# A change to a kernel

A Trainium2 kernel in Tile. Each change is traced through the code before it is run; then its result is given, and at the end why.

## The inputs

From the reference program:

~~~python
D_MODEL = 1024
BATCH = 1
SEQ = 512
DEPTH = 2
N_A_LAYERS = DEPTH // 2
N_B_LAYERS = DEPTH - N_A_LAYERS
CHUNK = 128
A_WIDTH = D_MODEL
A_GROUPS = 8
A_GROUP_DIM = A_WIDTH // A_GROUPS
HEAD_DIM = 64
N_Q_HEADS = D_MODEL // HEAD_DIM
N_KV_HEADS = 4
GQA_GROUP = N_Q_HEADS // N_KV_HEADS
WINDOW = 128
BLOCK = 128
D_FF = 2816
CONV_WIDTH = 3
PLE_DIM = 256
EPS = 1e-6
kernel_name = "yoco_gmlp_swa_sink_hybrid"
_drawn_inputs = setup_inputs
def setup_inputs(seed: int = 0) -> dict:
    key = jax.random.key(seed)
    ks = jax.random.split(key, 26)
    f32 = jnp.float32
    def nrm(k, shape, scale):
        return jax.random.normal(k, shape, f32) * scale
    def gain(k, shape):
        return 1.0 + 0.02 * jax.random.normal(k, shape, f32)
    d = D_MODEL
    return {
        "x": nrm(ks[0], (BATCH, SEQ, d), 1.0),
        "p": nrm(ks[1], (DEPTH, BATCH, SEQ, PLE_DIM), 1.0),
        "norm_mix": gain(ks[2], (DEPTH, d)),
        "norm_ffn": gain(ks[3], (DEPTH, d)),
        "norm_ple": gain(ks[4], (DEPTH, d)),
        "norm_kv": gain(ks[5], (d,)),
        "norm_final": gain(ks[6], (d,)),
        "a_w_in": nrm(ks[7], (N_A_LAYERS, d, 2 * A_WIDTH), d ** -0.5),
        "a_norm_v": gain(ks[8], (N_A_LAYERS, A_WIDTH)),
        "a_w_s": nrm(ks[9], (N_A_LAYERS, A_GROUPS, CHUNK, CHUNK), CHUNK ** -0.5),
        "a_b_s": 1.0 + nrm(ks[10], (N_A_LAYERS, A_GROUPS, CHUNK), 0.02),
        "a_w_out": nrm(ks[11], (N_A_LAYERS, A_WIDTH, d), A_WIDTH ** -0.5),
        "w_kv": nrm(ks[12], (d, 2 * N_KV_HEADS * HEAD_DIM), d ** -0.5),
        "b_w_q": nrm(ks[13], (N_B_LAYERS, d, N_Q_HEADS * HEAD_DIM), d ** -0.5),
        "b_sinks": nrm(ks[14], (N_B_LAYERS, N_Q_HEADS), 0.5),
        "b_w_o": nrm(ks[15], (N_B_LAYERS, N_Q_HEADS * HEAD_DIM, d), (N_Q_HEADS * HEAD_DIM) ** -0.5),
        "f_w_up": nrm(ks[16], (DEPTH, d, 2 * D_FF), d ** -0.5),
        "f_conv_w": nrm(ks[17], (DEPTH, CONV_WIDTH, 2 * D_FF), CONV_WIDTH ** -0.5),
        "f_conv_b": nrm(ks[18], (DEPTH, 2 * D_FF), 0.01),
        "f_w_down": nrm(ks[19], (DEPTH, D_FF, d), D_FF ** -0.5),
        "ple_w_in": nrm(ks[20], (DEPTH, PLE_DIM, d), PLE_DIM ** -0.5),
        "ple_w_gate": nrm(ks[21], (DEPTH, d, d), d ** -0.5),
        "ple_b_gate": nrm(ks[22], (DEPTH, d), 0.01),
    }
def setup_inputs(seed=0):
    import zlib
    import numpy as np
    out = dict(_drawn_inputs(seed))
    spreads = {}
    factors = {'norm_mix': 3.428,
     'norm_ffn': 3.746,
     'norm_ple': 64.0,
     'norm_kv': 8.0,
     'norm_final': 7.486,
     'a_norm_v': 7.98,
     'a_b_s': 5.419,
     'b_sinks': 22.768,
     'f_conv_b': 7.294,
     'ple_b_gate': 64.0}
    for name, (base, spread) in spreads.items():
        noise = np.random.default_rng([zlib.crc32(name.encode()), seed]).standard_normal(out[name].shape)
        drawn = base * np.exp(spread * noise) if base else spread * noise
        out[name] = __import__('jax').numpy.asarray(drawn.astype(out[name].dtype))
    for name, factor in factors.items():
        out[name] = (out[name] * factor).astype(out[name].dtype)
    return out
~~~

## The kernel

This version passes the check below.

~~~python
from contextlib import ExitStack
import concourse.bass as bass
import concourse.tile as tile
from concourse import mybir
from concourse._compat import with_exitstack
from concourse.masks import make_identity
F32 = mybir.dt.float32
F32R = mybir.dt.float32r
AF = mybir.ActivationFunctionType
ALU = mybir.AluOpType
P = 128
D = 1024
S = 512
KD = D // P
NC = S // P
FF = 2816
NJ = FF // P
PARTS = [(0, 8), (8, 15), (15, 22)]
SLOTS = 9
HEADS = 16
HD = 64
GROUPS = 4
GQ = HEADS // GROUPS
EPS = 1e-6
FAR = 1e37
FILL = {2: (1, 0), 3: (1, 1), 5: (2, 0), 7: (2, 1), 9: (3, 0), 11: (3, 1)}
VEC = {}
_at = 0
for _name, _n in [
    ("norm_mix", 2 * KD), ("norm_ffn", 2 * KD), ("norm_ple", 2 * KD), ("norm_kv", KD),
    ("norm_final", KD), ("a_norm_v", KD), ("conv_w", 2 * 3 * 2 * NJ), ("conv_b", 2 * 2 * NJ),
    ("ple_b_gate", 2 * KD),
]:
    VEC[_name] = _at
    _at += _n
NVEC = _at
UNIT = 1024
WBUFS = 4
FIRST = [(0, 2), (2, 4), (4, 8)]
@with_exitstack
def tile_yoco(ctx: ExitStack, tc: tile.TileContext, t, out: bass.AP):
    nc = tc.nc
    const = ctx.enter_context(tc.tile_pool(name="const", bufs=1))
    hp = ctx.enter_context(tc.tile_pool(name="hp", bufs=1))
    xp = ctx.enter_context(tc.tile_pool(name="xp", bufs=1))
    ap = ctx.enter_context(tc.tile_pool(name="arena", bufs=1))
    wp = ctx.enter_context(tc.tile_pool(name="wp", bufs=1))
    mp = ctx.enter_context(tc.tile_pool(name="mp", bufs=1))
    tp = ctx.enter_context(tc.tile_pool(name="tp", bufs=2))
    mmp = ctx.enter_context(tc.tile_pool(name="mmp", bufs=8, space=bass.MemoryType.PSUM))
    def psum(name):
        return mmp.tile([P, S], F32, tag="mm", name=name)
    pieces = []
    def plan(ap_, n, cols, own=None):
        if own and len(own) > 1:
            m = n // len(own)
            cuts = [(q * m, m) for q in range(len(own))]
        else:
            m = n if n <= UNIT else (n // cols + 1) // 2 * cols
            cuts = [(0, m), (m, n - m)] if m < n else [(0, n)]
        pieces.append((ap_, n, cuts, own))
    def plan_cols(w, n_chunks, kk, cols=256, k0=0):
        for c in range(n_chunks):
            plan(w[c, :, k0 * cols : (k0 + kk) * cols], kk * cols, cols)
    def plan_ffn(l):
        for i, (j0, j1) in enumerate(PARTS):
            if i == 0:
                plan_cols(t["w_up"][l], j1, KD)
            else:
                plan_cols(t["w_up"][l, j0 + 1 : j1], j1 - j0 - 1, KD)
            if i + 1 < len(PARTS):
                plan_cols(t["w_up"][l, j1 : j1 + 1], 1, KD)
            else:
                plan(t["pT"][l], 2 * S, S, own=[(mp, "m4", "m5")])
                plan_cols(t["w_pin"][l], 2, 4)
            plan_cols(t["w_down"][l], 4, j1 - j0, k0=j0)
    for k0, k1 in FIRST:
        plan(t["w_v"][0, :, k0 * 256 : k1 * 256], (k1 - k0) * 256, 256)
    plan_cols(t["w_v"][1:], 3, KD)
    plan_cols(t["w_u"], 4, KD)
    plan_cols(t["w_out"], 4, KD)
    plan_ffn(0)
    plan_cols(t["w_gate"][0], 4, KD)
    plan_cols(t["w_kv"][0:1], 1, KD)
    plan_cols(t["w_q"][0:1], 1, KD)
    plan_cols(t["w_kv"][1:2], 1, KD)
    plan_cols(t["w_q"][1:4], 3, KD)
    plan_cols(t["w_o"], 4, KD)
    plan_ffn(1)
    plan_cols(t["w_gate"][1], 2, KD)
    free = [j % SLOTS for j in range(NJ, NJ + 8)]
    for c in range(2):
        plan(t["w_gate"][1, 2 + c], 2 * UNIT, 256,
             own=[(ap, f"ah{q}", f"al{q}") for q in free[4 * c : 4 * c + 4]])
    units = [(i, q, lo, n) for i, p in enumerate(pieces) for q, (lo, n) in enumerate(p[2])]
    raws, ready = {}, {}
    state = {"raw": 0, "unit": 0, "next": 0, "tags": [0, 1, 2], "turn": 0, "pt": 0}
    def load(upto):
        while state["raw"] < min(upto, len(pieces)):
            j = state["raw"]
            a, m = pieces[j][:2]
            tags = state["tags"]
            r = wp.tile([P, 2 * UNIT], F32, tag=f"r{tags[state['turn'] % len(tags)]}", bufs=1, name=f"wraw{j}")
            state["turn"] += 1
            nc.sync.dma_start(r[:, :m], a)
            raws[j] = r
            state["raw"] += 1
    def pump(upto):
        while state["unit"] < min(upto, len(units)):
            i, q, lo, n = units[state["unit"]]
            load(i + 1)
            u = state["unit"]
            own = pieces[i][3]
            if own:
                pool, *tags = own[q]
                wh, wl = (pool.tile([P, n], F32R, tag=tg, name=f"own{u}_{tg}") for tg in tags)
            else:
                wh = wp.tile([P, UNIT], F32R, tag="wh", bufs=WBUFS, name=f"wh{u}")
                wl = wp.tile([P, UNIT], F32R, tag="wl", bufs=WBUFS, name=f"wl{u}")
            src = raws[i][:, lo : lo + n]
            nc.scalar.copy(wh[:, :n], src)
            nc.vector.tensor_sub(wl[:, :n], src, wh[:, :n].bitcast(F32))
            ready[u] = (wh, wl, n)
            state["unit"] += 1
    def take():
        u = state["next"]
        pump(u + 1)
        state["next"] += 1
        return ready.pop(u)
    def chunk(cols, kk, ahead=WBUFS):
        pump(state["next"] + ahead)
        parts = []
        while len(parts) < kk:
            wh, wl, n = take()
            parts += [(wh, wl, j * cols) for j in range(n // cols)]
        assert len(parts) == kk
        return parts
    def mm3(ps, parts, xs, c0, n=P, first=True, last=True):
        for k, ((wh, wl, off), (xh, xl)) in enumerate(zip(parts, xs)):
            a, b = off + c0, off + c0 + n
            st = first and k == 0
            en = last and k == len(parts) - 1
            nc.tensor.matmul(ps, wh[:, a:b], xh, start=st, stop=False)
            nc.tensor.matmul(ps, wh[:, a:b], xl, start=False, stop=False)
            nc.tensor.matmul(ps, wl[:, a:b], xh, start=False, stop=en)
    def mm3t(ps, xs, parts, c0, n, tok, first=True, last=True):
        for k, ((wh, wl, off), (xh, xl)) in enumerate(zip(parts, xs)):
            a, b = off + c0, off + c0 + n
            s = slice(tok * P, (tok + 1) * P)
            st = first and k == 0
            en = last and k == len(parts) - 1
            nc.tensor.matmul(ps, xh[:, s], wh[:, a:b], start=st, stop=False)
            nc.tensor.matmul(ps, xl[:, s], wh[:, a:b], start=False, stop=False)
            nc.tensor.matmul(ps, xh[:, s], wl[:, a:b], start=False, stop=en)
    vec = const.tile([P, NVEC], F32, name="vec")
    nc.sync.dma_start(vec, t["vec"])
    def v(name, i):
        c = VEC[name] + i
        return vec[:, c : c + 1]
    h = [hp.tile([P, S], F32, tag=f"h{k}", name=f"h{k}") for k in range(KD)]
    for i, (k0, k1) in enumerate(FIRST):
        load(i + 1)
        for k in range(k0, k1):
            nc.sync.dma_start(h[k], t["xT"][k])
    ones = const.tile([P, P], F32, name="ones")
    nc.vector.memset(ones, 1.0 / D)
    eps = const.tile([P, 1], F32, name="eps")
    nc.vector.memset(eps, EPS)
    def split_scaled(src, g, hi, lo):
        nc.scalar.activation(hi, src, AF.Copy, scale=g)
        nc.vector.scalar_tensor_tensor(lo, src, g, hi.bitcast(F32), op0=ALU.mult, op1=ALU.subtract)
    def split(src, hi, lo):
        nc.scalar.copy(hi, src)
        nc.vector.tensor_sub(lo, src, hi.bitcast(F32))
    def xtiles(pool, pre, tags):
        res = []
        for k in range(KD):
            hi = pool.tile([P, S], F32R, tag=f"{tags}h{k}", name=f"{pre}h{k}")
            lo = pool.tile([P, S], F32R, tag=f"{tags}l{k}", name=f"{pre}l{k}")
            res.append((hi, lo))
        return res
    class Norm:
        def __init__(self, name, gains):
            self.name = name
            self.xs = [(xtiles(pool, f"{name}{i}", tags), g) for i, (pool, tags, g) in enumerate(gains)]
            self.acc = None
        def split(self, k, i):
            xs, g = self.xs[i]
            split_scaled(h[k], g(k), *xs[k])
        def square(self, k):
            sq = tp.tile([P, S], F32, tag="sq", name=f"{self.name}sq{k}")
            nc.scalar.activation(sq, h[k], AF.Square)
            if self.acc is None:
                self.acc = sq
            else:
                acc = tp.tile([P, S], F32, tag="acc", name=f"{self.name}acc{k}")
                nc.gpsimd.tensor_add(acc, self.acc, sq)
                self.acc = acc
        def take(self, k):
            self.split(k, 0)
            self.square(k)
        def rstd(self):
            ps = psum(f"{self.name}ms")
            nc.tensor.matmul(ps, ones, self.acc, start=True, stop=True)
            std = tp.tile([P, S], F32, tag="sq", name=f"{self.name}std")
            nc.scalar.activation(std, ps, AF.Sqrt, bias=eps)
            r = tp.tile([P, S], F32, tag="rstd", name=f"{self.name}rstd")
            nc.vector.reciprocal(r, std)
            return r
        def rstd_tok(self):
            ps = psum(f"{self.name}mst")
            for c in range(NC):
                nc.tensor.matmul(ps[:, c : c + 1], self.acc[:, c * P : (c + 1) * P], ones[:, 0:1],
                                 start=True, stop=True)
            std = tp.tile([P, NC], F32, tag="stdt", bufs=1, name=f"{self.name}stdt")
            nc.scalar.activation(std, ps[:, :NC], AF.Sqrt, bias=eps)
            r = tp.tile([P, NC], F32, tag="rstdt", bufs=1, name=f"{self.name}rstdt")
            nc.vector.reciprocal(r, std)
            return r
    def slope(hd):
        return 2.0 ** (-8.0 * (hd + 1) / HEADS)
    def gain(name, l=0):
        return lambda k: v(name, l * KD + k)
    def dense_add(xs, kk, norm, take_next=True):
        for c in range(4):
            parts = chunk(256, kk)
            for j in range(2):
                m = 2 * c + j
                ps = psum(f"d{m}")
                mm3(ps, parts, xs, j * P)
                nc.vector.tensor_add(h[m], h[m], ps)
                if norm is not None:
                    norm.take(m)
    def ffn(l, norm, nxt):
        xs = norm.xs[0][0]
        rstds = []
        def up(j):
            parts = chunk(256, KD)
            cs = []
            for s in range(2):
                ps = psum(f"up{j}_{s}")
                mm3(ps, parts, xs, s * P)
                if not rstds:
                    rstds.append(norm.rstd())
                hs = tp.tile([P, S], F32, tag="hs", name=f"hs{j}_{s}")
                nc.vector.tensor_mul(hs, ps, rstds[0])
                col = s * NJ + j
                cw = [v("conv_w", (l * 3 + i) * 2 * NJ + col) for i in range(3)]
                c = tp.tile([P, S], F32, tag=f"c{s}", name=f"c{j}_{s}")
                nc.scalar.activation(c, hs, AF.Identity, bias=v("conv_b", l * 2 * NJ + col), scale=cw[2])
                nc.vector.scalar_tensor_tensor(c[:, 1:], hs[:, : S - 1], cw[1], c[:, 1:], op0=ALU.mult, op1=ALU.add)
                nc.vector.scalar_tensor_tensor(c[:, 2:], hs[:, : S - 2], cw[0], c[:, 2:], op0=ALU.mult, op1=ALU.add)
                cs.append(c)
            a = tp.tile([P, S], F32, tag="sg", name=f"a{j}")
            nc.scalar.activation(a, cs[0], AF.Silu)
            nc.vector.tensor_mul(a, a, cs[1])
            hi = ap.tile([P, S], F32R, tag=f"ah{j % SLOTS}", name=f"ah{j}")
            lo = ap.tile([P, S], F32R, tag=f"al{j % SLOTS}", name=f"al{j}")
            split(a, hi, lo)
            return hi, lo
        act = [up(0)]
        pe = None
        for i, (j0, j1) in enumerate(PARTS):
            act += [up(j) for j in range(j0 + 1, j1)]
            last = j1 == NJ
            if last:
                pe = ple_in(l)
            nact = [] if last else [up(j1)]
            dense_add(act, j1 - j0, nxt if last else None)
            act = nact
        return pe
    def ple_in(l):
        pw = chunk(S, 2)
        px = [(a[:, o : o + S], b[:, o : o + S]) for a, b, o in pw]
        pe = []
        for c in range(2):
            parts = chunk(256, 4)
            for q in range(2):
                pq = mp.tile([P, 2, S], F32, tag=f"m{2 * c + q}", name=f"pe{c}_{q}")
                for j in range(2):
                    ps = psum(f"pin{c}_{q}_{j}")
                    mm3(ps, parts[2 * q : 2 * q + 2], px, j * P)
                    nc.scalar.copy(pq[:, j, :], ps)
                    pe.append(pq[:, j, :])
        return pe
    def ple(l, norm, nxt, pe):
        xs = norm.xs[0][0]
        rstd = None
        for c in range(4):
            parts = chunk(256, KD)
            for j in range(2):
                m = 2 * c + j
                ps = psum(f"gate{m}")
                mm3(ps, parts, xs, j * P)
                if rstd is None:
                    rstd = norm.rstd()
                z = tp.tile([P, S], F32, tag="hs", name=f"z{m}")
                nc.vector.tensor_mul(z, ps, rstd)
                sg = tp.tile([P, S], F32, tag="sg", name=f"gs{m}")
                nc.scalar.activation(sg, z, AF.Sigmoid, bias=v("ple_b_gate", l * KD + m))
                nc.vector.tensor_mul(sg, sg, pe[m])
                nc.vector.tensor_add(h[m], h[m], sg)
                nxt.take(m)
    n0 = Norm("n0", [(xp, "x", gain("norm_mix", 0))])
    xs = n0.xs[0][0]
    vps = [psum(f"v0_{c}") for c in range(NC)]
    for k0, k1 in FIRST:
        parts = chunk(256, k1 - k0, ahead=1)
        for k in range(k0, k1):
            n0.split(k, 0)
        for k in range(k0, k1):
            for c in range(NC):
                mm3t(vps[c][:, :256], xs[k : k + 1], parts[k - k0 : k - k0 + 1], 0, 256, c, k == 0, k == KD - 1)
    for k in range(KD):
        n0.square(k)
    ident = const.tile([P, P], F32, name="ident")
    make_identity(nc, ident)
    far = const.tile([P, 2 * P], F32, name="far")
    nc.gpsimd.iota(far, pattern=[[1, 2 * P]], base=-P, channel_multiplier=-1,
                   allow_small_or_imprecise_dtypes=True)
    nc.gpsimd.affine_select(out=far, in_=far, pattern=[[-1, 2 * P]], compare_op=ALU.is_ge,
                            fill=-FAR, base=P, channel_multiplier=1)
    nc.gpsimd.affine_select(out=far, in_=far, pattern=[[1, 2 * P]], compare_op=ALU.is_ge,
                            fill=-FAR, base=-1, channel_multiplier=-1)
    qscale = const.tile([P, KD], F32, name="qscale")
    for hd in range(HEADS):
        nc.gpsimd.memset(qscale[hd % 2 * HD : (hd % 2 + 1) * HD, hd // 2 : hd // 2 + 1], 1.0 / (8.0 * slope(hd)))
    wsT = mp.tile([P, 8, P], F32, tag="m4", name="wsT")
    nc.scalar.dma_start(wsT, t["wsT"])
    bS = mp.tile([P, 8, P], F32, tag="m5", name="bS")
    nc.scalar.dma_start(bS.rearrange("p a b -> p (a b)"), t["b_s"].partition_broadcast(P))
    sink = const.tile([P, HEADS], F32, name="sink")
    nc.scalar.dma_start(sink, t["sinks"].partition_broadcast(P))
    nc.gpsimd.affine_select(out=wsT, in_=wsT, pattern=[[0, 8], [1, P]], compare_op=ALU.is_ge,
                            fill=0.0, base=0, channel_multiplier=-1)
    rt = n0.rstd_tok()
    zv = [mp.tile([P, D], F32, tag=f"m{c}", name=f"zv{c}") for c in range(NC)]
    ssv = const.tile([P, NC, 4], F32, name="ssv")
    rstd = None
    for q in range(4):
        if q:
            parts = chunk(256, KD)
        for c in range(NC):
            if q:
                ps = psum(f"v{q}_{c}")
                mm3t(ps[:, :256], xs, parts, 0, 256, c)
            else:
                ps = vps[c]
            z = zv[c][:, q * 256 : (q + 1) * 256]
            nc.scalar.activation(z, ps[:, :256], AF.Gelu_apprx_tanh, scale=rt[:, c : c + 1])
            sq = tp.tile([P, S], F32, tag="sq", name=f"vsq{q}_{c}")
            nc.scalar.activation(sq[:, :256], z, AF.Square, accum_out=ssv[:, c, q : q + 1])
        if q == 0:
            rstd = n0.rstd()
    rv = const.tile([P, NC], F32, name="rv")
    nc.vector.tensor_reduce(rv, ssv, axis=mybir.AxisListType.X, op=ALU.add)
    nc.scalar.activation(rv, rv, AF.Sqrt, bias=eps, scale=1.0 / D)
    nc.vector.reciprocal(rv, rv)
    for c in range(NC):
        nc.vector.tensor_scalar_mul(zv[c], zv[c], rv[:, c : c + 1])
    us = []
    for c in range(4):
        parts = chunk(256, KD)
        for j in range(2):
            m = 2 * c + j
            ps = psum(f"u{m}")
            mm3(ps, parts, xs, j * P)
            z = tp.tile([P, S], F32, tag="hs", name=f"uz{m}")
            nc.vector.tensor_mul(z, ps, rstd)
            u = tp.tile([P, S], F32, tag="sg", name=f"u{m}")
            nc.scalar.activation(u, z, AF.Gelu_apprx_tanh)
            sp = psum(f"s{m}")
            for b in range(NC):
                nc.tensor.matmul(sp[:, b * P : (b + 1) * P], zv[b][:, m * P : (m + 1) * P], wsT[:, m, :],
                                 start=True, stop=True)
            s = tp.tile([P, S], F32, tag="c0", name=f"s{m}")
            nc.vector.scalar_tensor_tensor(
                s.rearrange("p (b t) -> p b t", b=NC), sp.rearrange("p (b t) -> p b t", b=NC), v("a_norm_v", m),
                bS[:, m : m + 1, :].to_broadcast([P, NC, P]), op0=ALU.mult, op1=ALU.add)
            nc.vector.tensor_mul(u, u, s)
            hi = ap.tile([P, S], F32R, tag=f"ah{m}", name=f"ush{m}")
            lo = ap.tile([P, S], F32R, tag=f"al{m}", name=f"usl{m}")
            split(u, hi, lo)
            us.append((hi, lo))
    nf = Norm("nf0", [(xp, "x", gain("norm_ffn", 0))])
    dense_add(us, KD, nf)
    npl = Norm("np0", [(xp, "x", gain("norm_ple", 0))])
    pe = ffn(0, nf, npl)
    nm = Norm("n1", [(ap, "a", gain("norm_kv")), (xp, "x", gain("norm_mix", 1))])
    ple(0, npl, nm, pe)
    xkv, xq = nm.xs[0][0], nm.xs[1][0]
    at = ctx.enter_context(tc.tile_pool(name="at", bufs=1))
    kh = [mp.tile([P, 2, S], F32R, tag=f"m{j}", name=f"kh{j}") for j in range(2)]
    kl = [mp.tile([P, 2, S], F32R, tag=f"m{2 + j}", name=f"kl{j}") for j in range(2)]
    sides = [slice(0, HD), slice(HD, P)]
    parts = chunk(256, KD)
    kps = []
    for j in range(2):
        ps = psum(f"k{j}")
        mm3(ps, parts, xkv, j * P)
        kps.append(ps)
        for k in range(4 * j, 4 * j + 4):
            nm.split(k, 1)
    rt = nm.rstd_tok()
    rstd = nm.rstd()
    def queries(parts, g, j):
        ps = psum(f"q{g}_{j}")
        mm3(ps, parts, xq, j * P)
        qf = tp.tile([P, S], F32, tag="sq", name=f"qf{g}_{j}")
        m = 2 * g + j
        nc.vector.scalar_tensor_tensor(qf, ps, qscale[:, m : m + 1], rstd, op0=ALU.mult, op1=ALU.mult)
        qs = []
        for e in range(2):
            q = tp.tile([P, S], F32R, tag=("hs", "sg", "c0", "c1")[2 * j + e], name=f"q{g}_{j}_{e}")
            me, it = sides[e], sides[1 - e]
            nc.scalar.copy(q[me, :], qf[me, :])
            nc.vector.tensor_sub(q[it, :], qf[me, :], q[me, :].bitcast(F32))
            qs.append(q)
        return qs
    parts = chunk(256, KD)
    state["tags"] = [0, 1]
    qs = {0: queries(parts, 0, 0)}
    for j in range(2):
        kf = tp.tile([P, S], F32, tag="acc", name=f"kf{j}")
        nc.vector.tensor_mul(kf, kps[j], rstd)
        for e in range(2):
            me = sides[e]
            for side in (me, sides[1 - e]):
                nc.scalar.copy(kh[j][side, e, :], kf[me, :])
            for side in sides:
                nc.vector.tensor_sub(kl[j][side, e, :], kf[me, :], kh[j][me, e, :].bitcast(F32))
    qs[0] += queries(parts, 0, 1)
    vt = wp.tile([P, 2, NC, 256], F32R, tag="r2", bufs=1, name="vt")
    def values(parts, c):
        ps = psum(f"vv{c}")
        mm3t(ps[:, :256], xkv, parts, 0, 256, c)
        nc.scalar.activation(vt[:, 0, c, :], ps[:, :256], AF.Copy, scale=rt[:, c : c + 1])
        nc.vector.scalar_tensor_tensor(vt[:, 1, c, :], ps[:, :256], rt[:, c : c + 1], vt[:, 0, c, :].bitcast(F32),
                                       op0=ALU.mult, op1=ALU.subtract)
    o2 = [[ap.tile([P, S], F32R, tag=f"a{x}{m}", name=f"o{x}{m}") for x in "hl"] for m in range(KD)]
    steps = [(g, n) for g in range(GROUPS) for n in range(NC)]
    live = {}
    def scores(i):
        g, n = steps[i]
        k0 = 0 if n else P
        nk = 2 * P - k0
        t0 = (n - 1) * P + k0
        pr = mp.tile([P, GQ, 2 * P], F32, tag=f"m{4 + i % 2}", name=f"pr{i}")
        mx = at.tile([P, GQ], F32, tag="mx", bufs=2, name=f"mx{i}")
        for e in range(GQ):
            if e % 2 == 0:
                sc = psum(f"sc{i}_{e}")
            o = sc[:, (e % 2) * 256 : (e % 2) * 256 + nk]
            q = qs[g][e][:, n * P : (n + 1) * P]
            nc.tensor.matmul(o, q, kh[g // 2][:, g % 2, t0 : t0 + nk], start=True, stop=False)
            nc.tensor.matmul(o, q, kl[g // 2][:, g % 2, t0 : t0 + nk], start=False, stop=True)
            hd = GQ * g + e
            nc.vector.tensor_tensor_reduce(out=pr[:, e, :nk], in0=far[:, k0:], in1=o, scale=slope(hd),
                                           scalar=sink[:, hd : hd + 1], op0=ALU.add, op1=ALU.max,
                                           accum_out=mx[:, e : e + 1])
        neg = at.tile([P, GQ], F32, tag="neg", bufs=2, name=f"neg{i}")
        nc.vector.tensor_scalar_mul(neg, mx, -1.0)
        sm = at.tile([P, GQ], F32, tag="sm", bufs=2, name=f"sm{i}")
        for e in range(GQ):
            nc.scalar.activation(pr[:, e, :nk], pr[:, e, :nk], AF.Exp, bias=neg[:, e : e + 1],
                                 accum_out=sm[:, e : e + 1])
        ds = at.tile([P, GQ], F32, tag="ds", bufs=2, name=f"ds{i}")
        nc.vector.tensor_add(ds, sink[:, GQ * g : GQ * (g + 1)], neg)
        nc.scalar.activation(ds, ds, AF.Exp)
        live[i] = (pr, nk, sm, ds)
    def weights(i):
        pr, nk, sm, ds = live[i]
        nc.vector.tensor_add(ds, ds, sm)
        nc.vector.reciprocal(ds, ds)
        dg = tp.tile([P, GQ, P], F32, tag="acc", name=f"dg{i}")
        for e in range(GQ):
            nc.gpsimd.tensor_scalar_mul(dg[:, e, :], ident, ds[:, e : e + 1])
        live[i] = (pr, nk, dg)
    def turn(i):
        pr, nk, dg = live[i]
        pts = []
        for b in range(nk // P):
            tr = psum(f"tr{i}_{b}")
            for e in range(GQ):
                nc.tensor.matmul(tr[:, e * P : (e + 1) * P], pr[:, e, b * P : (b + 1) * P], dg[:, e, :],
                                 start=True, stop=True)
            q = state["pt"] = (state["pt"] + 1) % 3
            pool, tag = (ap, f"{SLOTS - 1}") if q == 2 else (at, f"{q}")
            ph = pool.tile([P, S], F32R, tag=f"ah{tag}", name=f"ph{i}_{b}")
            pl = pool.tile([P, S], F32R, tag=f"al{tag}", name=f"pl{i}_{b}")
            split(tr, ph, pl)
            pts.append((ph, pl))
        live[i] = pts
    def mix(i):
        g, n = steps[i]
        pts = live.pop(i)
        ps = psum(f"pv{i}")
        for b, (ph, pl) in enumerate(pts):
            c = n - len(pts) + 1 + b
            vh, vl = (vt[:, x, c, g * HD : (g + 1) * HD] for x in range(2))
            end = b == len(pts) - 1
            nc.tensor.matmul(ps[:HD, :], vh, ph, start=b == 0, stop=False)
            nc.tensor.matmul(ps[:HD, :], vh, pl, start=False, stop=False)
            nc.tensor.matmul(ps[:HD, :], vl, ph, start=False, stop=end)
        cols = slice(n * P, (n + 1) * P)
        for e in range(GQ):
            oh, ol = o2[2 * g + e // 2]
            src = ps[:HD, e * P : (e + 1) * P]
            nc.scalar.copy(oh[sides[e % 2], cols], src)
            nc.vector.tensor_sub(ol[sides[e % 2], cols], src, oh[sides[e % 2], cols].bitcast(F32))
    box = {}
    def fill(i):
        if i < 2:
            if i == 0:
                box["v"] = chunk(256, KD)
            for c in (2 * i, 2 * i + 1):
                values(box["v"], c)
        elif i in FILL:
            g, j = FILL[i]
            if j == 0:
                box["q"] = chunk(256, KD)
                qs[g] = []
            qs[g] += queries(box["q"], g, j)
        elif 14 <= i <= 16:
            m = i - 14
            if m % 2 == 0:
                box[m // 2] = chunk(256, KD)
            ps = psum(f"o{m}")
            mm3(ps, box[m // 2][:6], o2[:6], m % 2 * P, last=False)
            box[f"o{m}"] = ps
    last = len(steps)
    for i in range(last + 2):
        if i < last:
            scores(i)
        fill(i)
        if 0 <= i - 2:
            mix(i - 2)
        if 0 <= i - 1 < last:
            turn(i - 1)
        if i < last:
            weights(i)
    state["tags"] = [0, 1, 2]
    nf = Norm("nf1", [(xp, "x", gain("norm_ffn", 1))])
    for c in range(4):
        parts = box[c] if c in box else chunk(256, KD)
        for m in (2 * c, 2 * c + 1):
            ps = box.get(f"o{m}")
            if ps is None:
                ps = psum(f"o{m}")
                mm3(ps, parts, o2, m % 2 * P)
            else:
                mm3(ps, parts[6:], o2[6:], m % 2 * P, first=False)
            nc.vector.tensor_add(h[m], h[m], ps)
            nf.take(m)
    npl = Norm("np1", [(xp, "x", gain("norm_ple", 1))])
    pe = ffn(1, nf, npl)
    xs = npl.xs[0][0]
    parts, rstd = [], None
    N = S // 2
    for hf in range(2):
        cols = slice(hf * N, (hf + 1) * N)
        xc = [(a[:, cols], b[:, cols]) for a, b in xs]
        ms, acc = None, None
        for m in range(KD):
            if hf == 0 and m % 2 == 0:
                parts.append(chunk(256, KD))
            ps = psum(f"gate{hf}_{m}")[:, :N]
            mm3(ps, parts[m // 2], xc, m % 2 * P)
            if rstd is None:
                rstd = npl.rstd()
            z = tp.tile([P, N], F32, tag="hs", name=f"z{hf}_{m}")
            nc.vector.tensor_mul(z, ps, rstd[:, cols])
            sg = tp.tile([P, N], F32, tag="sg", name=f"gs{hf}_{m}")
            nc.scalar.activation(sg, z, AF.Sigmoid, bias=v("ple_b_gate", KD + m))
            nc.vector.tensor_mul(sg, sg, pe[m][:, cols])
            nc.vector.tensor_add(h[m][:, cols], h[m][:, cols], sg)
            sq = tp.tile([P, N], F32, tag="sq", name=f"fsq{hf}_{m}")
            nc.scalar.activation(sq, h[m][:, cols], AF.Square)
            if m == 0 or m == KD - 1:
                nacc = sq
            else:
                nacc = tp.tile([P, N], F32, tag="acc", name=f"facc{hf}_{m}")
                nc.gpsimd.tensor_add(nacc, acc, sq)
            if m == KD - 1:
                ms = psum(f"fms{hf}")[:, :N]
                nc.tensor.matmul(ms, ones, acc, start=True, stop=False)
                nc.tensor.matmul(ms, ones, nacc, start=False, stop=True)
            acc = nacc
        std = tp.tile([P, N], F32, tag="c0", name=f"fstd{hf}")
        nc.scalar.activation(std, ms, AF.Sqrt, bias=eps)
        fr = tp.tile([P, N], F32, tag="c1", name=f"frstd{hf}")
        nc.vector.reciprocal(fr, std)
        for c in range(4):
            y = wp.tile([P, 2, N], F32, tag="r0" if c % 2 else "r1", bufs=1, name=f"y{hf}_{c}")
            for j in range(2):
                m = 2 * c + j
                nc.vector.scalar_tensor_tensor(y[:, j, :], h[m][:, cols], v("norm_final", m), fr,
                                               op0=ALU.mult, op1=ALU.mult)
            (nc.sync if c % 2 else nc.scalar).dma_start(
                out[2 * c : 2 * c + 2, :, cols].rearrange("k p s -> p k s"), y)
def _layout(inputs):
    import numpy as np
    a = {k: np.asarray(x) for k, x in inputs.items()}
    def rows(w):
        return w.reshape(w.shape[0] // P, P, w.shape[1]).transpose(1, 0, 2)
    def cols(w, n=256):
        r = rows(w)
        return r.reshape(P, r.shape[1], -1, n).transpose(2, 0, 1, 3).reshape(w.shape[1] // n, P, -1)
    def per_feature(x):
        return x.reshape(-1, P).T
    o = {}
    o["xT"] = a["x"][0].T.reshape(KD, P, S)
    o["pT"] = np.stack([rows(a["p"][l, 0].T) for l in range(2)])
    o["vec"] = np.concatenate(
        [per_feature(a[n]) for n in ("norm_mix", "norm_ffn", "norm_ple", "norm_kv", "norm_final", "a_norm_v",
                                     "f_conv_w", "f_conv_b", "ple_b_gate")], axis=1)
    o["wsT"] = a["a_w_s"][0].transpose(2, 0, 1)
    o["b_s"] = a["a_b_s"][0].reshape(-1)
    o["sinks"] = a["b_sinks"][0]
    o["w_u"] = cols(a["a_w_in"][0][:, :D])
    o["w_v"] = cols(a["a_w_in"][0][:, D:])
    o["w_out"] = cols(a["a_w_out"][0])
    up = []
    for l in range(2):
        w = a["f_w_up"][l]
        g, u = (rows(x).reshape(P, KD, NJ, P) for x in (w[:, :FF], w[:, FF:]))
        up.append(np.stack([g, u], axis=3).transpose(2, 0, 1, 3, 4).reshape(NJ, P, -1))
    o["w_up"] = np.stack(up)
    o["w_down"] = np.stack([cols(a["f_w_down"][l]) for l in range(2)])
    o["w_pin"] = np.stack([cols(a["ple_w_in"][l]).reshape(2, 2, P, -1).transpose(0, 2, 1, 3).reshape(2, P, -1)
                           for l in range(2)])
    o["w_gate"] = np.stack([cols(a["ple_w_gate"][l]) for l in range(2)])
    o["w_kv"] = cols(a["w_kv"])
    o["w_q"] = cols(a["b_w_q"][0])
    o["w_o"] = cols(a["b_w_o"][0])
    return {k: np.ascontiguousarray(x) for k, x in o.items()}
def kernel(**inputs):
    import numpy as np
    import concourse.bacc as bacc
    from concourse.bass_utils import run_bass_kernel_spmd
    nc = bacc.Bacc("TRN2", target_bir_lowering=False, num_devices=1)
    arrays, args = {}, {}
    for name, a in _layout(inputs).items():
        arrays[f"in_{name}"] = a
        args[name] = nc.dram_tensor(f"in_{name}", a.shape, mybir.dt.from_np(a.dtype), kind="ExternalInput").ap()
    out = nc.dram_tensor("out_0", (KD, P, S), F32, kind="ExternalOutput").ap()
    with tile.TileContext(nc) as tc:
        tile_yoco(tc, args, out)
    r = run_bass_kernel_spmd(nc, [arrays], core_ids=[0])
    y = np.asarray(r.results[0]["out_0"])
    return np.ascontiguousarray(y.reshape(D, S).T).reshape(1, S, D)
~~~

## The check

Each version is built for the chip and then run in the instruction-level simulator with its race detector on. The run must end, and the outputs must be finite and agree with the reference within bounds. A version can fail by a data race, a semaphore race, a deadlock, NaN or inf, wrong values, a read of memory that it has not written, or a refusal by the build. The simulator fills memory that was never written with NaN and refuses most reads of bytes that still belong to an earlier tile. Tile gives a tile its slot at its first write; tiles of one tag take their slots in the order in which the code first writes them, while other ready work may be reordered; a deadlock over slots is found when the kernel is built. The race detector takes semaphore waits and drains, with what follows from them, as order. Queue order serves between TensorE's matmuls and transposes, except in the row-tile case below; on another engine it does not order a compute instruction's write after an earlier compute instruction's read, whatever the distance. It also counts as data races, when nothing orders them, two engines on one PSUM bank and 32-partition quadrant, reads included; two matmuls from different row tiles of one tiling mode into one bank and quadrant; and two Pool instructions in which different Q7 cores both read or both write the same 16 partitions, the cores being counted from each operand's start partition. A wait on an engine's compute instruction covers its earlier compute instructions. Most reads of SBUF or PSUM bytes last written under another tensor's name are refused, padding included.

## Change 1, to the kernel above

~~~diff
--- before.py
+++ after.py
@@ -36,7 +36,7 @@
 NVEC = _at
 UNIT = 1024
 WBUFS = 4
-FIRST = [(0, 2), (2, 4), (4, 8)]
+FIRST = [(0, 1), (1, 2), (2, 4), (4, 8)]
 @with_exitstack
 def tile_yoco(ctx: ExitStack, tc: tile.TileContext, t, out: bass.AP):
     nc = tc.nc
@@ -163,9 +163,13 @@
         for k in range(k0, k1):
             nc.sync.dma_start(h[k], t["xT"][k])
     ones = const.tile([P, P], F32, name="ones")
-    nc.vector.memset(ones, 1.0 / D)
-    eps = const.tile([P, 1], F32, name="eps")
-    nc.vector.memset(eps, EPS)
+    nc.vector.memset(ones, 1.0)
+    mean = const.tile([P, 1], F32, name="mean")
+    nc.vector.memset(mean, 1.0 / D)
+    minus_half = const.tile([P, NC], F32, name="minus_half")
+    nc.vector.memset(minus_half, -0.5)
+    ident = const.tile([P, P], F32, name="ident")
+    make_identity(nc, ident)
     def split_scaled(src, g, hi, lo):
         nc.scalar.activation(hi, src, AF.Copy, scale=g)
         nc.vector.scalar_tensor_tensor(lo, src, g, hi.bitcast(F32), op0=ALU.mult, op1=ALU.subtract)
@@ -199,24 +203,30 @@
         def take(self, k):
             self.split(k, 0)
             self.square(k)
+        def begin(self):
+            ps = psum(f"{self.name}ms")
+            for c in range(NC):
+                nc.tensor.matmul(ps[:, c : c + 1], self.acc[:, c * P : (c + 1) * P], mean, start=True, stop=True)
+            self.rt = inv_root(ps[:, :NC], self.name)
+            return self.rt
         def rstd(self):
-            ps = psum(f"{self.name}ms")
-            nc.tensor.matmul(ps, ones, self.acc, start=True, stop=True)
-            std = tp.tile([P, S], F32, tag="sq", name=f"{self.name}std")
-            nc.scalar.activation(std, ps, AF.Sqrt, bias=eps)
             r = tp.tile([P, S], F32, tag="rstd", name=f"{self.name}rstd")
-            nc.vector.reciprocal(r, std)
+            nc.scalar.copy(r, spread(self.rt, NC, self.name))
             return r
-        def rstd_tok(self):
-            ps = psum(f"{self.name}mst")
-            for c in range(NC):
-                nc.tensor.matmul(ps[:, c : c + 1], self.acc[:, c * P : (c + 1) * P], ones[:, 0:1],
-                                 start=True, stop=True)
-            std = tp.tile([P, NC], F32, tag="stdt", bufs=1, name=f"{self.name}stdt")
-            nc.scalar.activation(std, ps[:, :NC], AF.Sqrt, bias=eps)
-            r = tp.tile([P, NC], F32, tag="rstdt", bufs=1, name=f"{self.name}rstdt")
-            nc.vector.reciprocal(r, std)
-            return r
+    def inv_root(ms, name, scale=1.0):
+        n = ms.shape[1]
+        m = const.tile([P, n], F32, tag=f"ms{n}", bufs=2, name=f"{name}m")
+        nc.vector.tensor_scalar(m, ms, scale, EPS, op0=ALU.mult, op1=ALU.add)
+        r = const.tile([P, n], F32, tag=f"rt{n}", bufs=2, name=f"{name}rt")
+        nc.gpsimd.tensor_tensor(r, m, minus_half[:, :n], op=ALU.pow)
+        return r
+    def spread(r, n, name):
+        dg = tp.tile([P, n, P], F32, tag="acc", name=f"{name}dg")
+        ps = psum(f"{name}sp")
+        for c in range(n):
+            nc.vector.tensor_scalar_mul(dg[:, c, :], ident, r[:, c : c + 1])
+            nc.tensor.matmul(ps[:, c * P : (c + 1) * P], ones, dg[:, c, :], start=True, stop=True)
+        return ps[:, : n * P]
     def slope(hd):
         return 2.0 ** (-8.0 * (hd + 1) / HEADS)
     def gain(name, l=0):
@@ -236,14 +246,16 @@
         rstds = []
         def up(j):
             parts = chunk(256, KD)
-            cs = []
+            pss, cs = [], []
             for s in range(2):
                 ps = psum(f"up{j}_{s}")
                 mm3(ps, parts, xs, s * P)
-                if not rstds:
-                    rstds.append(norm.rstd())
+                pss.append(ps)
+                if j == 0:
+                    rstds.append((norm.begin, norm.rstd)[s]())
+            for s, ps in enumerate(pss):
                 hs = tp.tile([P, S], F32, tag="hs", name=f"hs{j}_{s}")
-                nc.vector.tensor_mul(hs, ps, rstds[0])
+                nc.vector.tensor_mul(hs, ps, rstds[1])
                 col = s * NJ + j
                 cw = [v("conv_w", (l * 3 + i) * 2 * NJ + col) for i in range(3)]
                 c = tp.tile([P, S], F32, tag=f"c{s}", name=f"c{j}_{s}")
@@ -288,14 +300,17 @@
         rstd = None
         for c in range(4):
             parts = chunk(256, KD)
+            pss = []
+            for j in range(2):
+                ps = psum(f"gate{c}_{j}")
+                mm3(ps, parts, xs, j * P)
+                pss.append(ps)
+                if c == 0:
+                    rstd = (norm.begin, norm.rstd)[j]()
             for j in range(2):
                 m = 2 * c + j
-                ps = psum(f"gate{m}")
-                mm3(ps, parts, xs, j * P)
-                if rstd is None:
-                    rstd = norm.rstd()
                 z = tp.tile([P, S], F32, tag="hs", name=f"z{m}")
-                nc.vector.tensor_mul(z, ps, rstd)
+                nc.vector.tensor_mul(z, pss[j], rstd)
                 sg = tp.tile([P, S], F32, tag="sg", name=f"gs{m}")
                 nc.scalar.activation(sg, z, AF.Sigmoid, bias=v("ple_b_gate", l * KD + m))
                 nc.vector.tensor_mul(sg, sg, pe[m])
@@ -313,8 +328,12 @@
                 mm3t(vps[c][:, :256], xs[k : k + 1], parts[k - k0 : k - k0 + 1], 0, 256, c, k == 0, k == KD - 1)
     for k in range(KD):
         n0.square(k)
-    ident = const.tile([P, P], F32, name="ident")
-    make_identity(nc, ident)
+    parts = chunk(256, KD)
+    for c in range(NC):
+        ps = psum(f"v1_{c}")
+        mm3t(ps[:, :256], xs, parts, 0, 256, c)
+        vps.append(ps)
+    rt = n0.begin()
     far = const.tile([P, 2 * P], F32, name="far")
     nc.gpsimd.iota(far, pattern=[[1, 2 * P]], base=-P, channel_multiplier=-1,
                    allow_small_or_imprecise_dtypes=True)
@@ -326,36 +345,33 @@
     for hd in range(HEADS):
         nc.gpsimd.memset(qscale[hd % 2 * HD : (hd % 2 + 1) * HD, hd // 2 : hd // 2 + 1], 1.0 / (8.0 * slope(hd)))
     wsT = mp.tile([P, 8, P], F32, tag="m4", name="wsT")
-    nc.scalar.dma_start(wsT, t["wsT"])
+    nc.sync.dma_start(wsT, t["wsT"])
     bS = mp.tile([P, 8, P], F32, tag="m5", name="bS")
-    nc.scalar.dma_start(bS.rearrange("p a b -> p (a b)"), t["b_s"].partition_broadcast(P))
+    nc.sync.dma_start(bS.rearrange("p a b -> p (a b)"), t["b_s"].partition_broadcast(P))
     sink = const.tile([P, HEADS], F32, name="sink")
-    nc.scalar.dma_start(sink, t["sinks"].partition_broadcast(P))
+    nc.sync.dma_start(sink, t["sinks"].partition_broadcast(P))
     nc.gpsimd.affine_select(out=wsT, in_=wsT, pattern=[[0, 8], [1, P]], compare_op=ALU.is_ge,
                             fill=0.0, base=0, channel_multiplier=-1)
-    rt = n0.rstd_tok()
     zv = [mp.tile([P, D], F32, tag=f"m{c}", name=f"zv{c}") for c in range(NC)]
     ssv = const.tile([P, NC, 4], F32, name="ssv")
-    rstd = None
     for q in range(4):
-        if q:
+        if q >= 2:
             parts = chunk(256, KD)
         for c in range(NC):
-            if q:
+            if q >= 2:
                 ps = psum(f"v{q}_{c}")
                 mm3t(ps[:, :256], xs, parts, 0, 256, c)
             else:
-                ps = vps[c]
+                ps = vps[NC * q + c]
             z = zv[c][:, q * 256 : (q + 1) * 256]
             nc.scalar.activation(z, ps[:, :256], AF.Gelu_apprx_tanh, scale=rt[:, c : c + 1])
             sq = tp.tile([P, S], F32, tag="sq", name=f"vsq{q}_{c}")
             nc.scalar.activation(sq[:, :256], z, AF.Square, accum_out=ssv[:, c, q : q + 1])
-        if q == 0:
+        if q == 2:
             rstd = n0.rstd()
-    rv = const.tile([P, NC], F32, name="rv")
-    nc.vector.tensor_reduce(rv, ssv, axis=mybir.AxisListType.X, op=ALU.add)
-    nc.scalar.activation(rv, rv, AF.Sqrt, bias=eps, scale=1.0 / D)
-    nc.vector.reciprocal(rv, rv)
+    sv = const.tile([P, NC], F32, name="sv")
+    nc.vector.tensor_reduce(sv, ssv, axis=mybir.AxisListType.X, op=ALU.add)
+    rv = inv_root(sv, "v", 1.0 / D)
     for c in range(NC):
         nc.vector.tensor_scalar_mul(zv[c], zv[c], rv[:, c : c + 1])
     us = []
@@ -401,7 +417,8 @@
         kps.append(ps)
         for k in range(4 * j, 4 * j + 4):
             nm.split(k, 1)
-    rt = nm.rstd_tok()
+        if j == 0:
+            rt = nm.begin()
     rstd = nm.rstd()
     def queries(parts, g, j):
         ps = psum(f"q{g}_{j}")
@@ -419,7 +436,7 @@
         return qs
     parts = chunk(256, KD)
     state["tags"] = [0, 1]
-    qs = {0: queries(parts, 0, 0)}
+    qs = {0: []}
     for j in range(2):
         kf = tp.tile([P, S], F32, tag="acc", name=f"kf{j}")
         nc.vector.tensor_mul(kf, kps[j], rstd)
@@ -427,9 +444,9 @@
             me = sides[e]
             for side in (me, sides[1 - e]):
                 nc.scalar.copy(kh[j][side, e, :], kf[me, :])
-            for side in sides:
-                nc.vector.tensor_sub(kl[j][side, e, :], kf[me, :], kh[j][me, e, :].bitcast(F32))
-    qs[0] += queries(parts, 0, 1)
+            for side, eng in ((me, nc.vector), (sides[1 - e], nc.gpsimd)):
+                eng.tensor_sub(kl[j][side, e, :], kf[me, :], kh[j][me, e, :].bitcast(F32))
+        qs[0] += queries(parts, 0, j)
     vt = wp.tile([P, 2, NC, 256], F32R, tag="r2", bufs=1, name="vt")
     def values(parts, c):
         ps = psum(f"vv{c}")
@@ -555,49 +572,69 @@
     npl = Norm("np1", [(xp, "x", gain("norm_ple", 1))])
     pe = ffn(1, nf, npl)
     xs = npl.xs[0][0]
-    parts, rstd = [], None
     N = S // 2
-    for hf in range(2):
-        cols = slice(hf * N, (hf + 1) * N)
-        xc = [(a[:, cols], b[:, cols]) for a, b in xs]
-        ms, acc = None, None
-        for m in range(KD):
-            if hf == 0 and m % 2 == 0:
-                parts.append(chunk(256, KD))
-            ps = psum(f"gate{hf}_{m}")[:, :N]
-            mm3(ps, parts[m // 2], xc, m % 2 * P)
-            if rstd is None:
-                rstd = npl.rstd()
+    half = [slice(hf * N, (hf + 1) * N) for hf in range(2)]
+    parts, acc, last_sq, root = [], {}, {}, {}
+    def gate(hf, c):
+        if hf == 0:
+            parts.append(chunk(256, KD))
+        pss = []
+        for j in range(2):
+            ps = psum(f"gate{hf}_{c}_{j}")[:, :N]
+            mm3(ps, parts[c], [(a[:, half[hf]], b[:, half[hf]]) for a, b in xs], j * P)
+            pss.append(ps)
+        return pss
+    def gated(hf, c, pss):
+        for m, ps in zip((2 * c, 2 * c + 1), pss):
             z = tp.tile([P, N], F32, tag="hs", name=f"z{hf}_{m}")
-            nc.vector.tensor_mul(z, ps, rstd[:, cols])
+            nc.vector.tensor_mul(z, ps, rstd[:, half[hf]])
             sg = tp.tile([P, N], F32, tag="sg", name=f"gs{hf}_{m}")
             nc.scalar.activation(sg, z, AF.Sigmoid, bias=v("ple_b_gate", KD + m))
-            nc.vector.tensor_mul(sg, sg, pe[m][:, cols])
-            nc.vector.tensor_add(h[m][:, cols], h[m][:, cols], sg)
+            nc.vector.tensor_mul(sg, sg, pe[m][:, half[hf]])
+            hm = h[m][:, half[hf]]
+            nc.vector.tensor_add(hm, hm, sg)
             sq = tp.tile([P, N], F32, tag="sq", name=f"fsq{hf}_{m}")
-            nc.scalar.activation(sq, h[m][:, cols], AF.Square)
-            if m == 0 or m == KD - 1:
-                nacc = sq
+            nc.scalar.activation(sq, hm, AF.Square)
+            if m == KD - 1:
+                last_sq[hf] = sq
+            elif m == 0:
+                acc[hf] = sq
             else:
-                nacc = tp.tile([P, N], F32, tag="acc", name=f"facc{hf}_{m}")
-                nc.gpsimd.tensor_add(nacc, acc, sq)
-            if m == KD - 1:
-                ms = psum(f"fms{hf}")[:, :N]
-                nc.tensor.matmul(ms, ones, acc, start=True, stop=False)
-                nc.tensor.matmul(ms, ones, nacc, start=False, stop=True)
-            acc = nacc
-        std = tp.tile([P, N], F32, tag="c0", name=f"fstd{hf}")
-        nc.scalar.activation(std, ms, AF.Sqrt, bias=eps)
-        fr = tp.tile([P, N], F32, tag="c1", name=f"frstd{hf}")
-        nc.vector.reciprocal(fr, std)
+                a = tp.tile([P, N], F32, tag="c0", name=f"facc{hf}_{m}")
+                nc.gpsimd.tensor_add(a, acc[hf], sq)
+                acc[hf] = a
+    def final_root(hf):
+        ps = psum(f"fms{hf}")
+        for c in range(N // P):
+            for i, a in enumerate((acc[hf], last_sq[hf])):
+                nc.tensor.matmul(ps[:, c : c + 1], a[:, c * P : (c + 1) * P], mean, start=i == 0, stop=i == 1)
+        root[hf] = inv_root(ps[:, : N // P], f"fin{hf}")
+    def final(hf):
+        r = spread(root[hf], N // P, f"fin{hf}")
         for c in range(4):
-            y = wp.tile([P, 2, N], F32, tag="r0" if c % 2 else "r1", bufs=1, name=f"y{hf}_{c}")
+            y = (mp if c == 3 else wp).tile([P, 2, N], F32, tag="m4" if c == 3 else f"r{c}", bufs=1, name=f"y{hf}_{c}")
             for j in range(2):
                 m = 2 * c + j
-                nc.vector.scalar_tensor_tensor(y[:, j, :], h[m][:, cols], v("norm_final", m), fr,
+                nc.vector.scalar_tensor_tensor(y[:, j, :], h[m][:, half[hf]], v("norm_final", m), r,
                                                op0=ALU.mult, op1=ALU.mult)
             (nc.sync if c % 2 else nc.scalar).dma_start(
-                out[2 * c : 2 * c + 2, :, cols].rearrange("k p s -> p k s"), y)
+                out[2 * c : 2 * c + 2, :, half[hf]].rearrange("k p s -> p k s"), y)
+    held = gate(0, 0)
+    npl.begin()
+    pss = gate(0, 1)
+    rstd = npl.rstd()
+    gated(0, 0, held)
+    gated(0, 1, pss)
+    for c in (2, 3):
+        gated(0, c, gate(0, c))
+    for c in range(4):
+        gated(1, c, gate(1, c))
+        if c == 0:
+            final_root(0)
+        if c == 1:
+            final(0)
+    final_root(1)
+    final(1)
 def _layout(inputs):
     import numpy as np
     a = {k: np.asarray(x) for k, x in inputs.items()}
~~~

### Trace

**1. Inventory of the hunks.**
- `FIRST` grows to four pieces: 256, 256, 512 and 1024 columns. It touches `load`, tags r0..r2 and the wh/wl ring.
- Constants: `ones` is now 1.0. New are `mean` [P,1] and `minus_half` [P,4], `ident` moves earlier, and `eps` is gone.
- `Norm.begin` (PSUM tile, four one-column matmuls, `inv_root`), `Norm.rstd` via `spread`, and removal of `rstd_tok`.
- `inv_root`: Vector multiply-add, then Pool `pow`. `spread`: tag "acc" and one PSUM tile.
- `ffn.up` and `ple`: two PSUM tiles are held before their readers.
- Start: `v1_0..3` are computed before `rt = n0.begin()`.
- Three small loads move from the scalar to the sync queue.
- The `q` loop uses `vps[NC * q + c]` for q < 2, with `rstd` at q == 2. `rv` comes from `inv_root`.
- K section: `begin` after j = 0, half of the `kl` subtractions on Pool, queries inside the j loop.
- Tail: `gate`, `gated`, `final_root`, `final`, with y on r0..r2 and m4.

**2. `FIRST` with four pieces.** The loop calls `load(1)` to `load(4)`. Tags are turn % 3, so wraw0..2 take r0, r1, r2 and wraw3 takes r0 again. Can wraw3 block for ever? wraw0's only readers are the `nc.scalar.copy` and `tensor_sub` in `pump`, for unit 0. They need wraw0 and a free wh/wl slot, and four are free. They need nothing from wraw3, so r0 is released. The h loads behind it also depend on nothing in a cycle. Piece sizes: `chunk(256, 1)` takes one unit of 256 columns, one part, and the assert holds. The piece (4, 8) has n = 1024 ≤ UNIT, one unit, 4 parts. Closed by `m = n if n <= UNIT`.

**3. Constants.** `ones`, `mean`, `minus_half` and `ident` are all written before `begin` or `spread` reads them. `mean` as moving operand is [128,1] F32 and the left side is `acc[:, c*P:(c+1)*P]`, [128,128]. The output [128,1] holds sum/D per token, as the output of the matmuls in `rstd_tok` did. No remaining line names `eps`.

**4. `inv_root`.** `tensor_scalar` on Vector reads PSUM once, which is legal, and writes SBUF. The Pool `tensor_tensor` reads `m` and `minus_half[:, :n]`, both SBUF, so Pool stays off PSUM. The result is (ms+EPS)^-0.5. For n = 4, `ms4` and `rt4` have two buffers each. The size is a few bytes. Whether `pow` builds on Pool is not something the Trainium skill says, and no printed line refuses it.

**5. `spread`.** `dg[:, c, :]` is diag(r[:, c]), and `ones.T @ dg` broadcasts r over partitions, in token order. Columns c*P..(c+1)*P lie in one bank. Each matmul starts its own group in disjoint columns and does not accumulate later, so bit clearing is harmless. Values match the old `rstd`.

**6. PSUM occupancy at the start.** Every `psum` call makes a [128,512] F32 tile, 2 KiB, one bank, tag "mm", and the pool has `bufs=8`, all eight banks. Counting first writes in order:
- `vps = [psum(f"v0_{c}") for c in range(NC)]`: 4 tiles, first written in the `FIRST` loop at k = 0. Slots 1 to 4.
- The new lines `ps = psum(f"v1_{c}")`, `mm3t(...)`, `vps.append(ps)`: c = 0 takes slot 5, c = 1 slot 6, c = 2 slot 7, c = 3 slot 8.
- `rt = n0.begin()` calls `psum("n0ms")`: the ninth tile, first written by the matmul of c = 0.

No PSUM tile precedes `v0_0`, so there is no other slot to reuse. The ninth tile needs one of the eight released.

**7. Who releases `v0_0`?** Its readers, after the accumulating matmuls, are in the q loop: `ps = vps[NC * q + c]` then `nc.scalar.activation(z, ps[:, :256], AF.Gelu_apprx_tanh, scale=rt[:, c : c + 1])`. For q = 0, c = 0 this reads v0_0 with scale `rt[:, 0:1]`. The same holds for v0_1..3 and, at q = 1, for v1_0..3. None has another reader.

**8. Where does `rt` come from?** From `self.rt = inv_root(ps[:, :NC], self.name)`, whose `tensor_scalar` reads the `n0ms` tile. So Gelu on v0_0 waits for rt, rt waits for `n0ms`, and `n0ms` waits for the slot of a v tile, which waits for Gelu. Can reordering break this? Could `n0ms` be written before `v1_3`? Tiles of one tag are first written in code order, and v1_3 precedes n0ms, so it gets the last slot. The matmuls of v1_3 depend only on xs and weights (tag wh/wl, released by earlier matmuls), so nothing else stops them. The cycle closes on every schedule.

**9. Comparison with the earlier version.** There only 4 v tiles were live when `rstd_tok` took the fifth, followed by readers of `rt`. Four slots remained, so that cycle did not exist. The count of 8 does not conflict with the passing code.

**10. Remaining places.** `ffn.up(0)` holds two PSUM tiles plus ms and sp: 4 ≤ 8. `ple` is the same. K section: k0, ms, k1, sp and one q tile: 5. The last `gate` calls: two held, ms, two more, sp: 6. `final(0)` keeps one spread tile while gates run, within 8. Tag "acc" in `final` comes from `spread`, and `facc` moved to c0. The y tile on m4 follows the own weights pT there, whose readers finished in `ple_in`. The moved sync loads only change the queue.

**11. Weighing.** The start of the kernel needs nine PSUM slots from a pool of eight, and every possible release depends on the ninth tile. This is certain and the build's slot allocation meets it before any simulation. The remaining uncertainty is an operand refusal earlier in tracing, such as Pool `pow`. The forecast is a deadlock over the "mm" slots.

Verdict before the run: it deadlocks (chance of passing: 2 in 100).

### Result

The version deadlocked.

~~~text
DeadlockException: Deadlock detected!
Tile n0ms_414 (needed by I-415, InstMatmult from kernel.py::209) is waiting for a slot of tag 'mm' of pool 'mmp' (bufs=8); all of that tag's slots are held by v0_0_132, v0_1_133, v0_2_134, v0_3_135, v1_0_314, v1_1_339, v1_2_364, v1_3_389.
Tile wraw10_934 (needed by I-935, InstDMACopy from kernel.py::105) is waiting for a slot of tag 'r1' of pool 'wp' (bufs=1); all of that tag's slots are held by wraw7_618.
Tile wraw11_1026 (needed by I-1027, InstDMACopy from kernel.py::105) is waiting for a slot of tag 'r2' of pool 'wp' (bufs=1); all of that tag's slots are held by wraw8_750.
Tile wh10_620 (needed by I-622, InstTensorCopy from kernel.py::121) is waiting for a slot of tag 'wh' of pool 'wp' (bufs=4); all of that tag's slots are held by wh6_306, wh7_310, wh8_486, wh9_490.
Tile wraw12_1134 (needed by I-1135, InstDMACopy from kernel.py::105) is waiting for a slot of tag 'r0' of pool 'wp' (bufs=1); all of that tag's slots are held by wraw9_842.
If the tiles on a line above must be live at the same time, raise bufs= for their tag or give some of them another tag.
  line 684, in kernel: with tile.TileContext(nc) as tc:
~~~

## Why change 1 failed

Another version passed the same check. Against the failing version:

~~~diff
--- before.py
+++ after.py
@@ -328,11 +328,16 @@
                 mm3t(vps[c][:, :256], xs[k : k + 1], parts[k - k0 : k - k0 + 1], 0, 256, c, k == 0, k == KD - 1)
     for k in range(KD):
         n0.square(k)
-    parts = chunk(256, KD)
-    for c in range(NC):
-        ps = psum(f"v1_{c}")
-        mm3t(ps[:, :256], xs, parts, 0, 256, c)
-        vps.append(ps)
+    def gate_values(q):
+        parts = chunk(256, KD)
+        res = []
+        for c in range(NC):
+            if c % 2 == 0:
+                ps = psum(f"v{q}_{c}")
+            res.append(ps[:, c % 2 * 256 : c % 2 * 256 + 256])
+            mm3t(res[c], xs, parts, 0, 256, c)
+        return res
+    vps = {0: [ps[:, :256] for ps in vps], 1: gate_values(1)}
     rt = n0.begin()
     far = const.tile([P, 2 * P], F32, name="far")
     nc.gpsimd.iota(far, pattern=[[1, 2 * P]], base=-P, channel_multiplier=-1,
@@ -356,15 +361,10 @@
     ssv = const.tile([P, NC, 4], F32, name="ssv")
     for q in range(4):
         if q >= 2:
-            parts = chunk(256, KD)
+            vps[q] = gate_values(q)
         for c in range(NC):
-            if q >= 2:
-                ps = psum(f"v{q}_{c}")
-                mm3t(ps[:, :256], xs, parts, 0, 256, c)
-            else:
-                ps = vps[NC * q + c]
             z = zv[c][:, q * 256 : (q + 1) * 256]
-            nc.scalar.activation(z, ps[:, :256], AF.Gelu_apprx_tanh, scale=rt[:, c : c + 1])
+            nc.scalar.activation(z, vps[q][c], AF.Gelu_apprx_tanh, scale=rt[:, c : c + 1])
             sq = tp.tile([P, S], F32, tag="sq", name=f"vsq{q}_{c}")
             nc.scalar.activation(sq[:, :256], z, AF.Square, accum_out=ssv[:, c, q : q + 1])
         if q == 2:
~~~

The build's slot allocation stops on tag `mm` of pool `mmp`, declared with `bufs=8`. The four tiles `v0_0` to `v0_3` are written first, then the new loop with `ps = psum(f"v1_{c}")` writes `v1_0` to `v1_3`. That makes eight. `rt = n0.begin()` then asks for `n0ms`, the ninth.

The only readers that could free a v tile are the Gelu activations with `scale=rt[:, c : c + 1]`. `rt` comes from `inv_root(ps[:, :NC], self.name)`, which reads `n0ms`, so the wait closes on itself. Slots go in code order at first write, by the check's stated rule, so `n0ms` cannot overtake `v1_3`. The message lists exactly these eight holders. Its `wh10` and `wraw` lines are likely consequences: wh6 to wh9 hold weights for the value quarters q = 2 and 3, whose PSUM tiles queue behind `n0ms`.

The repair's `gate_values` opens a tile only when `c % 2 == 0` and puts two 256-column results in it. Quarter 1 then takes two tiles, so 4 + 2 = 6 and `n0ms` is the seventh. Later quarters can wait, because `rt` is then computable and the Gelus free slots. This cures the cycle. The two results in a bank are safe: the first group's matmuls are all issued before the second's `start=True`, which clears written-bits and not data.

On a chip. The build stops while the instructions are being ordered, so no program exists and nothing reaches a chip.

The trace in hindsight. Steps 6 to 8 decided it, and the message's eight holders match step 6's list one for one. One false count: step 9 says that once `rstd_tok` took the fifth, "Four slots remained"; with 4 v tiles and that fifth tile in 8 slots, three were free. The conclusion there still holds. Step 4 left open whether Pool `pow` builds. The repair leaves that line unchanged and its version passed, which settles it for this check. Step 10 named no second fault, but gave no check to the Pool `tensor_sub` on `kl`, which is also unchanged in the passing version.

To carry over. When a change computes more PSUM results ahead of the scale that their readers need, count the tiles of that tag first written before the tile that produces the scale, and include that tile. If the count exceeds `bufs` and every earlier tile's release depends on that scale, the build deadlocks.
